# A change to a kernel

A Trainium2 kernel in Tile. Each change is traced through the code before it is run; then its result is given, and at the end why.

## The inputs

From the reference program:

~~~python
D_MODEL = 1024
BATCH = 1
SEQ = 1024
DEPTH = 2
HEAD_DIM = 64
ATTN_HEADS = 8
ATTN_KV_HEADS = 2
ATTN_GROUP = ATTN_HEADS // ATTN_KV_HEADS
WINDOW = 128
ATTN_BLOCK = 128
ROPE_THETA = 10000.0
RET_HEADS = 4
RET_DK = 64
RET_DV = 64
RET_CHUNK = 128
GLA_HEADS = 4
GLA_DK = 32
GLA_DV = 64
GLA_CHUNK = 64
GLA_GATE_RANK = 16
GLA_GATE_NORMALIZER = 16.0
EPS = 1e-6
ATTN_W = ATTN_HEADS * HEAD_DIM
RET_W = RET_HEADS * RET_DV
GLA_W = GLA_HEADS * GLA_DV
D_MIX = ATTN_W + RET_W + GLA_W
IN_SIZES = (
    ATTN_HEADS * HEAD_DIM, ATTN_KV_HEADS * HEAD_DIM, ATTN_KV_HEADS * HEAD_DIM, ATTN_W,
    RET_HEADS * RET_DK, RET_HEADS * RET_DK, RET_HEADS * RET_DV, RET_W,
    GLA_HEADS * GLA_DK, GLA_HEADS * GLA_DK, GLA_HEADS * GLA_DV, GLA_W,
    GLA_GATE_RANK,
)
D_IN = sum(IN_SIZES)
IN_SPLITS = [int(s) for s in np.cumsum(IN_SIZES)[:-1]]
kernel_name = "hymba_style_swa_retention_gla_hybrid"
_drawn_inputs = setup_inputs
def setup_inputs(seed: int = 0) -> dict:
    key = jax.random.key(seed)
    ks = jax.random.split(key, 16)
    f32 = jnp.float32
    x = jax.random.normal(ks[0], (BATCH, SEQ, D_MODEL), f32)
    c = jax.random.normal(ks[1], (BATCH, D_MODEL), f32)
    positions = jnp.broadcast_to(jnp.arange(SEQ, dtype=jnp.int32)[None, :], (BATCH, SEQ))
    w_mod = jax.random.normal(ks[2], (DEPTH, D_MODEL, 3 * D_MODEL), f32) * (0.5 * D_MODEL ** -0.5)
    b_mod = jax.random.normal(ks[3], (DEPTH, 3 * D_MODEL), f32) * 0.01
    pre_norm_gain = 1.0 + 0.02 * jax.random.normal(ks[4], (DEPTH, D_MODEL), f32)
    post_norm_gain = 1.0 + 0.02 * jax.random.normal(ks[5], (DEPTH, D_MODEL), f32)
    w_in = jax.random.normal(ks[6], (DEPTH, D_MODEL, D_IN), f32) * (D_MODEL ** -0.5)
    attn_sinks = 0.5 * jax.random.normal(ks[7], (DEPTH, ATTN_HEADS), f32)
    gla_gate_w = jax.random.normal(ks[8], (DEPTH, GLA_GATE_RANK, GLA_HEADS * GLA_DK), f32) * (GLA_GATE_RANK ** -0.5)
    gla_gate_b = 0.01 * jax.random.normal(ks[9], (DEPTH, GLA_HEADS * GLA_DK), f32)
    gla_norm_gain = 1.0 + 0.02 * jax.random.normal(ks[10], (DEPTH, GLA_DV), f32)
    w_out = jax.random.normal(ks[11], (DEPTH, D_MIX, D_MODEL), f32) * (D_MIX ** -0.5)
    return {"x": x, "c": c, "positions": positions, "w_mod": w_mod, "b_mod": b_mod,
            "pre_norm_gain": pre_norm_gain, "post_norm_gain": post_norm_gain, "w_in": w_in,
            "attn_sinks": attn_sinks, "gla_gate_w": gla_gate_w, "gla_gate_b": gla_gate_b,
            "gla_norm_gain": gla_norm_gain, "w_out": w_out}
def setup_inputs(seed=0):
    import zlib
    import numpy as np
    out = dict(_drawn_inputs(seed))
    spreads = {}
    factors = {'b_mod': 2.88,
     'pre_norm_gain': 3.588,
     'post_norm_gain': 6.445,
     'attn_sinks': 22.73,
     'gla_gate_b': 8.0,
     'gla_norm_gain': 8.0}
    for name, (base, spread) in spreads.items():
        noise = np.random.default_rng([zlib.crc32(name.encode()), seed]).standard_normal(out[name].shape)
        drawn = base * np.exp(spread * noise) if base else spread * noise
        out[name] = __import__('jax').numpy.asarray(drawn.astype(out[name].dtype))
    for name, factor in factors.items():
        out[name] = (out[name] * factor).astype(out[name].dtype)
    return out
~~~

## The kernel

This version passes the check below. Parts that the changes do not touch are left out, as marked.

~~~python
import math
from contextlib import ExitStack, contextmanager
import numpy as np
import concourse.bass as bass
import concourse.tile as tile
from concourse import bass_utils, mybir
from concourse._compat import with_exitstack
F32 = mybir.dt.float32
F32R = mybir.dt.float32r
I32 = mybir.dt.int32
AF = mybir.ActivationFunctionType
ALU = mybir.AluOpType
AX = mybir.AxisListType
P = 128
# ... lines 15 to 50 left out
def host_constants():
# ... lines 52 to 72 left out
    c["ones"] = np.ones((P, 4), f)
    r = np.ones((P, 256), f)
# ... lines 75 to 86 left out
    def add(self, name, on, run, after=(), take=(), give=(), rank=None, at=0.0, size=0):
        bias, e = TWEAK.get(str(name), (0.0, None))
        on = {e: on[e]} if e else on
        after = [a if isinstance(a, tuple) and isinstance(a[-1], float) else (a, 0.0) for a in after]
# ... lines 91 to 146 left out
def trunk(ctx: ExitStack, tc: tile.TileContext, ins, cst, out):
# ... lines 148 to 155 left out
    cp = ctx.enter_context(tc.tile_pool(name="const", bufs=1))
    bp = ctx.enter_context(tc.tile_pool(name="big", bufs=1))
    gp = ctx.enter_context(tc.tile_pool(name="work", bufs=2))
    skew(cp, "cpad", CPAD)
    skew(gp, "gpad", GPAD)
    ps = ctx.enter_context(tc.tile_pool(name="psum", bufs=3, space=bass.MemoryType.PSUM))
# ... lines 162 to 204 left out
    def mult(dst, lhsT, rhs, start, stop, cost=None):
        T.matmul(dst, lhsT, rhs, start=start, stop=stop)
        if cost is not None:
            clk[0] += cost
            return
        n = 1
        for d in rhs.shape[1:]:
            n *= d
        c = n / 2400.0
        if rhs.dtype == F32R:
            c = max(c, 0.107 if lhsT.shape[-1] > 64 else 0.055)
        else:
            c = max(4 * c, 0.21 if n > 2 else 0.03)
        clk[0] += c
# ... lines 219 to 293 left out
    ones = cload("ones", eng=A)
    allones = ones[:, 0:1].to_broadcast((P, P))
    pos_i = gp.tile([8, P], I32, tag="t1", name="posi", bufs=B1)
    A.dma_start(pos_i, pos_in.rearrange("o (t p) -> (o t) p", p=P))
    freq = cload("freq", eng=A)
    c_act = cp.tile([P, 8], F32, name="c_act")
    th0 = small(8)
    A.activation(th0, c_nat, AF.Tanh, scale=0.5)
    V.scalar_tensor_tensor(c_act, th0, 1.0, c_nat, ALU.add, ALU.mult)
    V.tensor_scalar(c_act, c_act, 0.5, None, ALU.mult)
    mhalf = cp.tile([P, 8], F32, name="mhalf")
    V.memset(mhalf, -0.5)
    xs = dr.tile([NT, P, D], F32, name="xs")
    mixS = dr.tile([NT, P, 2, KT, P], F32, name="mixS")
    mixF = dr.tile([NT, P, KT, P], F32, name="mixF")
    aoS = dr.tile([NT, P, 4, P], F32, name="aoS")
    sgS = dr.tile([NT, P, 256], F32, name="sgS")
    srS = dr.tile([NT, P, 256], F32, name="srS")
    twS = dr.tile([4, 4, P, 512], F32, name="twS")
    tabS = dr.tile([NP_, P, 2, 256], F32, name="tabS")
    modc = {}
    modg = {}
    def mod_rows(l, j, eng=nc.sync):
        rows = t1()[0:16, 0:P]
        eng.dma_start(rows[0:8, :], b_mod[l:l + 1, j * D:(j + 1) * D].rearrange("o (k p) -> (o k) p", p=P))
        eng.dma_start(rows[8:16, :], pre_g[l:l + 1, :].rearrange("o (k p) -> (o k) p", p=P))
        return rows
    def mod_rows_t(rows, pool=aux):
        pr = pool()
        transp(pr[:, 0:16], rows, ident[0:16, 0:16])
        rc = small(16)
        V.tensor_copy(rc, pr[:, 0:16])
        return rc
    def mod_cols(l, j, hh, pm, rc):
        res = modc[(l, j)]
        ks = slice(4 * hh, 4 * hh + 4)
        if j == 0:
            V.tensor_tensor(res[:, ks], pm[:, 0:4], rc[:, ks], ALU.add)
        else:
            col = small(4)
            V.tensor_tensor(col, pm[:, 0:4], rc[:, ks], ALU.add)
            V.scalar_tensor_tensor(res[:, ks], col, 1.0, rc[:, 8 + 4 * hh:12 + 4 * hh], ALU.add, ALU.mult)
    def mod_tile(l, j):
        modc[(l, j)] = cp.tile([P, KT], F32, name=nm(f"mod{j}"), tag=f"mod{j}")
    rc0 = []
    def mod_third(l, j):
        wv = w_mod[l].rearrange("(p k) n -> p k n", k=KT)
        if j < 2:
            mod_tile(l, j)
            rows = mod_rows(l, j)
            yield lat("mod1", l)
            rc = mod_rows_t(rows)
        else:
            res = cp.tile([P, D], F32, name=nm("modg"), tag="modg")
            modg[l] = res
        wts = []
        def part(hh, k):
            wt = stage()
            c0 = j * D + 512 * hh
            dma("lwm", wt, wv[:, k, c0:c0 + 512])
            return wt
        for hh in range(2):
            c0 = j * D + 512 * hh
            acc = gp.tile([P, 512], F32, tag="acc", name=nm("acc"), bufs=1)
            if j == 2:
                G.memset(acc, 0.0)
                nc.sync.dma_start(acc[0:1, :], b_mod[l:l + 1, c0:c0 + 512])
            for k in range(KT):
                if wts:
                    wt = wts.pop()
                else:
                    wt = part(hh, k)
                    yield lat("mod2", l)
                n = KT * hh + k + 1
                if n < 2 * KT:
                    wts.append(part(n // KT, n % KT))
                if k == 0 and j < 2:
                    V.tensor_scalar(acc, wt, c_act[:, k:k + 1], None, ALU.mult)
                else:
                    V.scalar_tensor_tensor(acc, wt, c_act[:, k:k + 1], acc, ALU.mult, ALU.add)
                if k < KT - 1:
                    yield lat("mod2", l)
            yield lat("mod3", l)
# ... lines 377 to 383 stand in the diff
            else:
                mult(pm, allones, acc, True, True)
                gain = stage()
                nc.sync.dma_start(gain, post_g[l:l + 1, 512 * hh:512 * hh + 512].to_broadcast((P, 512)))
                V.tensor_tensor(res[:, 512 * hh:512 * hh + 512], pm, gain, ALU.mult)
            yield lat("mod5", l)
        flag(("mod", l, j), lat("mod6", l))
    def mod_all(l, js, after=None):
        if after is not None:
            yield (0.0, after)
        else:
            yield L["ms"]
        for j in js:
            yield from mod_third(l, j)
    sincos = cp.tile([P, NT, 2, 64], F32, name="sincos")
    TWO_PI = 2.0 * math.pi
    def cw_consts(scale):
        rest = TWO_PI
        cs = []
        for _ in range(4):
            e = math.floor(math.log2(abs(rest))) if rest else 0
            q = 2.0 ** (e - 10)
            v = math.floor(rest / q) * q
            cs.append(v)
            rest -= v
        return [v * scale for v in cs]
    MAGIC = 1.5 * 2.0 ** 23
    posf = cp.tile([P, 8], F32, name="posf")
    def angle_steps(ang, nn):
        PIF = float(np.nextafter(np.float32(math.pi), np.float32(0)))
        def whole(scale):
            V.tensor_scalar(nn, ang, scale, MAGIC, ALU.mult, ALU.add)
        def turns():
            V.tensor_scalar(nn, nn, MAGIC, None, ALU.subtract)
        def less(cv):
            V.scalar_tensor_tensor(ang, nn, -cv, ang, ALU.mult, ALU.add)
        for n in (4096.0, 1.0):
            yield lambda n=n: whole(1.0 / (TWO_PI * n))
            yield turns
            for cv in cw_consts(n):
                yield lambda cv=cv: less(cv)
        yield lambda: V.tensor_scalar(ang, ang, PIF, -PIF, ALU.min, ALU.max)
    def tables_T():
        for p in range(NP_):
            yield L["tt1"]
            rep_ = t2()
            V.tensor_copy(rep_.rearrange("p (s t h k) -> p s t h k", s=2, t=2, h=4),
                          sincos[:, 2 * p:2 * p + 2, :, 0:32].rearrange("p t s k -> p s t k").unsqueeze(3)
                          .to_broadcast((P, 2, 2, 4, 32)))
            yield L["tt2"]
            pt = aux()
            for i in range(4):
                transp(pt[:, i * P:(i + 1) * P], rep_[:, i * P:(i + 1) * P], ident)
            tb = t2()
            A.activation(tb, pt, AF.Copy, scale=0.125)
            yield from pause("ya")
            nc.sync.dma_start(tabS[p], tb.rearrange("p (s n) -> p s n", s=2))
    gnc = cp.tile([P, DEPTH], F32, name="gnc")
    def unit(l, name):
        at = OUT_AT if name[0] == "o" else TURNED_AT if name in TURNED else PLAIN_AT
        return place(PLACE[l][name], at, 320 if name == ("gg" if l else "rq") else 256)
    queue, flying = [], []
    def convert():
        conv, st = flying.pop(0)
        conv(*st)
    def loader(l):
        while queue or flying:
            if queue:
                n, issue, conv = queue.pop(0)
                while flying and sum(len(s) for _, s in flying) + n > LAG + 1:
                    convert()
                flying.append((conv, issue()))
                yield L["ld1m"] if manual[0] else lat("ld1", l)
            else:
                convert()
                yield L["ld2m"] if manual[0] else lat("ld2", l)
        loading[0] = False
    loading = [False]
    def drain():
        while queue:
# ... lines 464 to 477 left out
    def load(l, name, first=None, kcs=range(KT // 2), later=False):
# ... lines 479 to 492 left out
        def conv(kc, st, sg=None):
# ... lines 494 to 499 left out
            elif first is not None:
# ... lines 501 to 620 left out
    def project(dst, l, t, w, n=256, ks=range(KT)):
        if ks[-1] == KT - 1:
            await_flag(("hT", l, t))
        c = slice((t % 2) * P, (t % 2) * P + P)
# ... lines 625 to 672 left out
    def modulated(l, t, j, x, by, lo_by):
# ... lines 674 to 676 left out
        for k in range(4):
            kt = 4 * j + k
            ks = slice(k * P, (k + 1) * P)
# ... lines 680 to 686 left out
        for i, h_ in enumerate(hf):
            ks = slice(2 * i, 2 * i + 2) if by == "S" else slice(0, 4)
            hv = h_.rearrange("p (k n) -> p k n", k=4)[:, ks]
            ko = slice(4 * j + ks.start, 4 * j + ks.stop)
# ... lines 691 to 751 left out
    for a in ORDER:
# ... lines 753 to 755 left out
        elif a[0] == "q":
# ... lines 757 to 775 left out
    def first_gates():
# ... lines 777 to 818 left out
        def rows_out(i):
            def run(e, u):
                if ("rs", i) not in cell:
                    cell[("rs", i)] = t2()
                c = slice(256 * u, 256 * u + 256)
# ... lines 824 to 826 left out
        def rows_turned(i):
            def run():
                cell[("rt", i)] = aux()
                for b in range(4):
                    bs = slice(b * P, (b + 1) * P)
# ... lines 832 to 837 left out
        def rows_end(i):
            ks, gs = slice(2 * i, 2 * i + 2), slice(8 + 2 * i, 10 + 2 * i)
# ... lines 840 to 872 left out
        def norm(t, after=(), at_=0.0):
# ... lines 874 to 891 left out
        def modulate(p, i):
            ks = slice(2 * i, 2 * i + 2)
            cuts = ((0, P), (P, 2 * P)) if (p, i) == (0, 0) else ((0, 2 * P),)
            def mod(e, c0, c1):
# ... lines 896 to 898 left out
                for u in range(2):
                    kt, c = 2 * i + u, slice(256 * u + c0, 256 * u + c1)
# ... lines 901 to 939 left out
        def gate_product(t, i):
            c = slice((t % 2) * P, (t % 2) * P + P)
# ... lines 942 to 970 left out
                V.tensor_tensor(ga[:, 1], cell[("pm", t)][:, 256:272], f(ga[:, 0]), ALU.subtract)
# ... lines 972 to 1095 left out
        sn, cs = sincos[:, :, 0, :], sincos[:, :, 1, :]
        def sines(e):
            rv = ang[0].rearrange("p (t k) -> p t k", t=NT)
            A.activation(cs, rv, AF.Sin, scale=0.5)
            A.activation(sn, rv, AF.Sin)
        def cosine(e):
            V.scalar_tensor_tensor(cs, cs, -2.0, cs, ALU.mult, ALU.mult)
            V.tensor_scalar(cs, cs, 1.0, None, ALU.add)
# ... lines 1104 to 1106 left out
        def gw_load(l):
            if not gwf:
                gwf.append(t1())
            c = slice(P * l, P * l + P)
# ... lines 1111 to 1153 left out
    stR = cp.tile([P, 2, P], F32, name="stR")
    stG = cp.tile([P, 4, 64], F32, name="stG")
    stC = cp.tile([P, 64], F32, name="stC")
    gz = {}
    def gla_tiles():
        for b in range(2):
# ... lines 1160 to 1164 left out
            else:
                gz["sc"] = [z_[:, 1024 * j:1024 * j + 1024].rearrange("p (c h q) -> p c h q", c=2, h=4)
                            for j in range(2)]
    def rotary(dst, src, nh, t, kind):
        s4 = src.rearrange("p (h c k) -> p h c k", h=nh, c=2)
        sn = sincos[:, t, 0, kind * 32:kind * 32 + 32]
        cs = sincos[:, t, 1, kind * 32:kind * 32 + 32]
# ... lines 1172 to 1174 left out
        V.tensor_tensor(d4, s4, cs.unsqueeze(1).unsqueeze(1).to_broadcast((P, nh, 2, 32)), ALU.mult)
# ... lines 1176 to 1203 left out
    def attn_rot(l, hf, g, w_):
        sn, cs = t2(), t2()
        for s, d in ((0, sn), (1, cs)):
# ... lines 1207 to 1209 left out
        for c in range(2):
            pm = mm()
            project_T(pm, l, hf, w_, c * P)
            V.tensor_tensor(u[c], pm, cs, ALU.mult)
# ... lines 1214 to 1234 left out
    def attn_two(l, ts, g, q):
# ... lines 1236 to 1245 left out
        for t in ts:
            pss[t] = [aux(), aux()]
            n = P if t == 0 else 2 * P
            cols = slice((t + 1) * P - n, (t + 1) * P)
            for j in range(2):
                qc = slice(P * (t % 4), P * (t % 4) + P)
                for i, (a, b) in enumerate(PASSES):
                    for r in range(2):
                        rr = slice(64 * r, 64 * r + 64)
# ... lines 1255 to 1293 left out
        po = aux()
        for i, t in enumerate(ts):
            for q_, (vt, pvv) in enumerate(mv[t]):
                for r in range(2):
                    mult(po[64 * r:64 * r + 64, 256 * i:256 * i + 256].rearrange("p (j n) -> p j n", j=2),
                         vt[:, 64 * r:64 * r + 64], h4(pvv)[:, r:4:2, :], q_ == 0, q_ == len(mv[t]) - 1, 0.215)
        ao = t2()
        copy("aoc", ao, po)
# ... lines 1302 to 1304 left out
    def store_mix(l, ts, kt0, src):
        def cols(d, *i):
            return d[(slice(ts[0], ts[1] + 1), slice(None)) + i].rearrange("t p k q -> p t k q")
        def four(x):
            return x.rearrange("p (t k q) -> p t k q", t=2, k=2)
        if l == DEPTH - 1 and ts[0] >= PLAIN:
            mf = t2()
            copy("mf", mf, src)
            dma("smh", cols(mixF, slice(kt0, kt0 + 2)), four(mf))
# ... lines 1314 to 1316 left out
        dma("smh", cols(mixS, 0, slice(kt0, kt0 + 2)), four(f(mh)))
        dma("sml", cols(mixS, 1, slice(kt0, kt0 + 2)), four(f(ml)))
    def head_norm_gate(l, ts, po, gate, scale, eps, kt0):
# ... lines 1320 to 1322 left out
        A.activation(sq, po, AF.Square)
# ... lines 1324 to 1328 left out
        V.tensor_tensor(heads(g1), heads(po), r.unsqueeze(2).to_broadcast((P, 8, 64)), ALU.mult)
# ... lines 1330 to 1361 left out
        yield lat("gz1", l)
        if t >= 4:
            yield (0.0, ("z", l, 0))
        pt = aux()
        transp(pt[0:48, 0:P], f(ga).rearrange("p a n -> p (a n)"), ident)
        A.activation(gat[l][0:48, (t % 4) * P:(t % 4 + 1) * P], pt[0:48, 0:P], AF.Copy)
        flag(("ga", l, t), lat("gz2", l))
    las = {}
    def gla_z(l, i):
        z = aux()
        mult(z, gwt[:, l, :], gat[l], True, True)
        flag(("z", l, i))
        return z
    def gla_abs(z):
        e, la = t2(), t2()
        A.activation(e, z, AF.Abs)
        V.tensor_scalar(la, z, 0.0, None, ALU.min)
        return e, la
    absz = {}
    def gla_log(l, i):
        if (l, i) not in absz:
            for t in range(4 * i, 4 * i + 4):
                yield (0.0, ("ga", l, t))
            yield (0.0, "gwt")
            absz[(l, i)] = gla_abs(gla_z(l, i))
        e, la = absz[(l, i)]
        A.activation(e, e, AF.Exp, scale=-1.0)
        yield from pause("yt")
        A.activation(e, e, AF.Ln, bias=1.0)
        yield from pause("ya")
        V.tensor_tensor(la, la, e, ALU.subtract)
        V.tensor_scalar(la, la, 1.0 / 16.0, None, ALU.mult)
        las[(l, i)] = la
        flag(("la", l, i), lat("gl1", l))
    dec = {}
    def b32(ap):
        return ap.rearrange("p (b i) -> p b i", i=32)
    def b16(ap):
        return ap.rearrange("p (m i) -> p m i", i=16)
    def cb32(ap):
        return ap.rearrange("p (c b i) -> p c b i", c=2, i=32)
    def gla_decays(l, p):
        yield (0.0, ("la", l, p // 2))
        if p > 0:
            yield (0.0, ("dec0", l, p - 1))
        la = las[(l, p // 2)][:, 256 * (p % 2):256 * (p % 2) + 256]
        lc, bc = t1(), t1()
        dA, dB, dC = t2(), t2(), t2()
        g = gp.tile([P, 2, 25], F32, tag="gs", name=nm("gs"), bufs=2)
        bw = dA[:, 0:256]
        V.tensor_scalar(lc, la, LOG_CLAMP, None, ALU.max)
        G.memset(g, 0.0)
        V.tensor_tensor_scan(bw, rmask, la, 0.0, ALU.mult, ALU.add)
        V.tensor_tensor_scan(bc, rmask, lc, 0.0, ALU.mult, ALU.add)
        ends = b32(bw)[:, :, 31:32]
        V.tensor_tensor(b32(dA[:, 256:512]), ends.to_broadcast((P, 8, 32)), b32(bw), ALU.subtract)
        yield lat("gda", l)
        mid = gp.tile([P, 32], F32, tag="mid", name=nm("mid"), bufs=1)
        V.scalar_tensor_tensor(mid, lc[:, 4::8], 0.5, bc[:, 3::8], ALU.mult, ALU.add)
        V.tensor_tensor(dB[:, 0:256].rearrange("p (b i) -> p b i", i=8), bc.rearrange("p (b i) -> p b i", i=8),
                        mid.unsqueeze(2).to_broadcast((P, 32, 8)), ALU.subtract)
        half = b32(bw)[:, :, 15:16].to_broadcast((P, 8, 16))
        eng("ak0").tensor_tensor(dC[:, 0:128].rearrange("p (m i) -> p m i", i=8),
                                 mid[:, 0::2].unsqueeze(2).to_broadcast((P, 16, 8)), b16(bc)[:, :, 0:8], ALU.subtract)
        eng("ak1").tensor_tensor(b16(dC[:, 128:256]), b32(bw)[:, :, 16:32], half, ALU.subtract)
        eng("ak2").tensor_tensor(b16(dC[:, 256:384]), half, b32(bw)[:, :, 0:16], ALU.subtract)
        eng("ak3").tensor_tensor(b16(dB[:, 256:512]), mid[:, 1::2].unsqueeze(2).to_broadcast((P, 16, 16)), b16(bc),
                                 ALU.subtract)
        yield lat("gdb", l)
        B4 = cb32(bw)[:, :, :, 31]
        V.tensor_copy(g[:, :, 8:19:5], B4[:, :, 1:4])
        V.tensor_tensor(g[:, :, 12:18:5], g[:, :, 8:14:5], B4[:, :, 2:4], ALU.add)
        V.tensor_tensor(g[:, :, 16:17], g[:, :, 12:13], B4[:, :, 3:4], ALU.add)
        for c in range(2):
            V.tensor_tensor_scan(g[:, c, 21:25], ones[:, 0:4], B4[:, c], 0.0, ALU.mult, ALU.add)
        yield lat("gdc", l)
        A.activation(g, g, AF.Exp)
        A.activation(dA, dA, AF.Exp)
        A.activation(dB, dB, AF.Exp)
        A.activation(dC[:, 0:384], dC[:, 0:384], AF.Exp)
# ... lines 1442 to 1447 stand in the diff
            yield (0.0, ("core", l, p - 1))
        dA, dB, dC, g = dec[(l, p)]
        flag(("dec0", l, p))
        kxz, kdz, scz = gz["kx"], gz["kd"], gz["sc"][p % 2]
        q, k = qk[:, 0:256], qk[:, 256:512]
        a1, ad = t2(), t2()
        V.tensor_tensor(a1, qk, dA, ALU.mult)
        V.tensor_tensor(ad, qk, dB, ALU.mult)
        q1, k1 = a1[:, 0:256], a1[:, 256:512]
        yield lat("gca", l)
        eng("kd0").tensor_tensor(b16(kdz[:, 0])[:, :, 0:8], b16(k)[:, :, 0:8],
                                 dC[:, 0:128].rearrange("p (m i) -> p m i", i=8), ALU.mult)
        eng("kd1").tensor_tensor(b32(kdz[:, 1])[:, :, 0:16], b32(k)[:, :, 0:16], b16(dC[:, 256:384]), ALU.mult)
        eng("kd2").tensor_tensor(b16(kdz[:, 2, 0:128]), b32(q)[:, :, 16:32], b16(dC[:, 128:256]), ALU.mult)
        def grown(i, at, src, by):
            d = kxz[:, i].rearrange("p c (b i) -> p c b i", i=32)[:, :, at]
            n = d.shape[2]
            eng(f"kx{i}").tensor_tensor(d, cb32(src)[:, :, at], by.unsqueeze(3).to_broadcast((P, 2, n, 32)), ALU.mult)
        grown(3, slice(0, 4), k1, g[:, :, 16:20])
        grown(2, slice(2, 4), q1, g[:, :, 3:14:10])
        grown(0, slice(0, 2), k1, g[:, :, 8:10])
        copy("kx1", kxz[:, 1].rearrange("p c (b i) -> p c b i", i=32)[:, :, 0:4:2], cb32(k1)[:, :, 0:4:2])
        yield lat("gcb", l)
        qb = t1()
        eng("qb").tensor_tensor(cb32(qb), cb32(q1), g[:, :, 20:24].unsqueeze(3).to_broadcast((P, 2, 4, 32)), ALU.mult)
        yield lat("gc2", l)
        pt = aux()
        for c in range(2):
            transp(pt[:, c * P:(c + 1) * P], kxz[:, 3, c], ident)
        kbn = t1()
        A.activation(kbn, pt[:, 0:256], AF.Copy)
        for c in range(2):
            while opened[0] > 1:
                yield 0.2
            sp = [aux() for _ in range(4)]
            hold[0] = turn_of[0]
            cs, ms = slice(P * c, P * c + P), slice(8 * c, 8 * c + 8)
# ... lines 1485 to 1503 stand in the diff
            for h in range(4):
                d, z_ = sp[h], scz[:, c, h]
                A.activation(z_[0:64, 32:P], d[0:64, 160:256], AF.Copy)
                V.copy_predicated(z_, mask2[:, 0:P], d[:, 0:P])
                copy("gcx", z_[64:96, 96:P], d[64:96, 256:288])
                V.copy_predicated(b32(z_)[:, :, 16:32], mask2[:, P:P + 4].unsqueeze(2).to_broadcast((P, 4, 16)),
                                  b16(d[:, 288:352]))
            yield lat("gc3", l)
        yield lat("gc4", l)
        both_ = aux()
        opened[0] += 1
        for c in range(2):
            t = 2 * p + c
            v = vs[c]
            if c:
                yield lat("gc6", l)
            if t > 0:
# ... lines 1521 to 1530 stand in the diff
                    mult(pst[32 * h:32 * h + 32, 0:64], kbn[:, c * P + 32 * h:c * P + 32 * h + 32],
                         v[:, 64 * h:64 * h + 64], True, True, 0.03)
                V.scalar_tensor_tensor(stC, stC, g[:, c, 24:25], pst[:, 0:64], ALU.mult, ALU.add)
                eng("stx").tensor_tensor(stG, stC.unsqueeze(1).to_broadcast((P, 4, 64)),
                                         hmask.unsqueeze(2).to_broadcast((P, 4, 64)), ALU.mult)
                flag(("stG", l, t + 1), lat("gc5", l))
        opened[0] -= 1
        flag(("core", l, p))
        job(gla_out(l, (2 * p, 2 * p + 1), both_))
    def gla_out(l, ts, po):
        yield from head_norm_gate(l, ts, po, gates_of(sgS, ts, "lsg"), 1.0 / 64.0, EPS, 6)
    def ret_rot(t, src, dec_):
        r = t1()
        rotary(r, src, 4, t, 1)
        eng("rdec").tensor_tensor(h4(r), h4(r), dec_.unsqueeze(2).to_broadcast((P, 4, 64)), ALU.mult)
        return r
    def ret_two(l, ts, qkv):
        yield lat("rc1", l)
        tts = {}
        for t in ts:
            q, k, v = qkv[t]
            pt = aux()
            for j in range(2):
                transp(pt[:, j * P:(j + 1) * P], q[:, j * P:(j + 1) * P], ident)
                transp(pt[:, (2 + j) * P:(3 + j) * P], k[:, j * P:(j + 1) * P], ident)
            tts[t] = t2()
            copy("rT", tts[t], pt)
        yield lat("rc2", l)
        sp = [aux(), aux()]
        for i, t in enumerate(ts):
# ... lines 1561 to 1568 stand in the diff
            for c in range(2):
                V.tensor_tensor(h4(scs[t])[:, c:4:2], sp[c][:, 256 * i:256 * i + 256].rearrange("p (h q) -> p h q", h=2),
                                causal.unsqueeze(1).to_broadcast((P, 2, P)), ALU.mult)
        yield lat("rc3", l)
        both_ = aux()
        opened[0] += 1
        for i, t in enumerate(ts):
            if t > 0:
                yield (0.0, ("stR", l, t))
            _, k, v = qkv[t]
# ... lines 1579 to 1598 stand in the diff
        job(ret_out(l, ts, both_))
    def ret_out(l, ts, po):
        yield from head_norm_gate(l, ts, po, gates_of(srS, ts, "lsr"), 4.0 / 64.0, 4.0 * EPS, 4)
    def y_half(l, t, nh, mixt, ss, yg):
        pm = mm()
        w0, w1 = used(l, f"o{2 * nh}"), used(l, f"o{2 * nh + 1}")
        accum(pm.rearrange("p (s n) -> p s n", s=2),
              lambda a, k: mixt[:, a, k, :], lambda b, k: both(w0[:, b, k, 0:256], w1[:, b, k, 0:256]))
        A.activation(yg, pm, AF.Square, accum_out=ss[:, nh:nh + 1])
        V.tensor_tensor(yg, pm, modg[l][:, 512 * nh:512 * nh + 512], ALU.mult)
    def y_last(l, mixt, ss, yg):
        s3 = small(3)
        for u in range(2):
            pm = mm()[:, 0:256]
            w = used(l, f"o{2 + u}")
            accum(pm, lambda a, k: mixt[:, a, k, :], lambda b, k: w[:, b, k, 0:256])
            c = slice(256 * u, 256 * u + 256)
            A.activation(yg[:, c], pm, AF.Square, accum_out=s3[:, u:u + 1])
            if u == 0:
                V.tensor_tensor(s3[:, 2:3], ss[:, 0:1], s3[:, 0:1], ALU.add)
                V.tensor_tensor(yg[:, c], pm, modg[l][:, 512 + 256 * u:768 + 256 * u], ALU.mult)
        r = rstd2(s3[:, 1:3])
        V.tensor_tensor(yg[:, c], pm, modg[l][:, 768:1024], ALU.mult)
        return r
    def load_mix(l, t):
        if t < 2:
            await_flag(("s", l, 1, t))
        for k in range(4):
            await_flag(("mix1", l, t, k))
        for kt0 in (4, 6):
            await_flag(("mix", l, t, kt0))
        mixt = mix_tile()
        for a in range(2):
            dma("lmix", f(mixt[:, a]), mixS[t, :, a])
        return mixt
    def finish(l, t, ss, yg, r=None):
        r = rstd2(ss) if r is None else r
        xt = [t2(), t2()]
        for j in range(2):
            sl = slice(512 * j, 512 * j + 512)
            dma("lx", xt[j], x_in[0, t * P:(t + 1) * P, sl] if l == 0 else xs[t, :, sl])
            V.scalar_tensor_tensor(xt[j], yg[j], r, xt[j], ALU.mult, ALU.add)
            dma("sx", out[0, t * P:(t + 1) * P, sl] if l == DEPTH - 1 else xs[t, :, sl], xt[j])
        yield lat("fin1", l)
        if l + 1 < DEPTH:
            yield from pre(l + 1, t, xt)
    def need_mix(l, t):
        for k in range(4):
            await_flag(("mix1", l, t, k))
        for kt0 in (4, 6):
            await_flag(("mix", l, t, kt0))
    def mpart(t, c):
        x = t2()
        dma("lmix", x.rearrange("p (k q) -> p k q", k=4), mixF[t, :, 4 * c:4 * c + 4, :])
        return x
    def slots(b):
        return b[:, :, 0:4, :], b[:, :, 4:8, :]
    class Two:
        def __init__(self, ab):
            self.ab = ab
        def __getitem__(self, i):
            return self.ab[i[1]][i[2] // 2][i[0], i[2] % 2, i[3]]
    def mix_ahead(m):
        l = DEPTH - 1
        for t in range(2):
            for k in range(4):
                yield (0.0, ("mix1", l, t, k))
            for kt0 in (4, 6):
                yield (0.0, ("mix", l, t, kt0))
        yield L["ma"]
        for t in range(2):
            m[t] = load_mix(l, t)
        flag("ahead")
    def last_output(l, ahead):
        gcol = [modg[l][:, 0:512], modg[l][:, 512:1024]]
        def kept():
            return gp.tile([P, 4, 129], F32, tag="smx", name=nm("kept"), bufs=SMB).rearrange("p h q -> p (h q)")[:, 0:512]
        def waste():
            return gp.tile([P, 512], F32, tag="acc", name=nm("sq"), bufs=1)
        def add(dst, bank, s):
            V.tensor_tensor(dst, bank, s, ALU.add)
        yg, ss = {}, {}
        def summed(t, nh, bank, s, c=slice(0, 512), i=None):
# ... lines 1682 to 1688 left out
            def rest():
# ... lines 1690 to 1693 left out
                yield L[("u2h" if c != slice(0, 512) else "u2") + z]
# ... lines 1695 to 1697 left out
        def end(t, n=2):
            z = "z" if n == 3 else "y" if t == NT - 2 else ""
            xt = [t2(), t2()]
            for j in range(2):
                sl = slice(512 * j, 512 * j + 512)
# ... lines 1703 to 1790 left out
        def prod(dst, a, name, start=True, stop=True, c=slice(0, 512)):
# ... lines 1792 to 1829 left out
        for p in range(1, NP_):
# ... lines 1831 to 1876 left out
            h0, h1 = slice(0, 256), slice(256, 512)
# ... lines 1878 to 1888 left out
    def layer(l):
# ... lines 1890 to 1927 left out
        G.memset(stR, 0.0)
# ... lines 1929 to 2004 left out
        def rows(d, hf, *i):
            return d[(slice(4 * hf, 4 * hf + 4), slice(None)) + i].rearrange("t p q -> p t q")
        def gate(g, hf, kk, pm):
# ... lines 2008 to 2021 left out
            ts = ms = slice(0, 4)
            if l == DEPTH - 1:
                t0 = max(PLAIN - 4 * hf, 0)
                if t0 < 4:
                    dma("sm0", rows(mixF, hf, k)[:, t0:4], tiles(ao, slice(t0, 4)))
                ts = slice(0, min(t0 + 1, 4)) if t0 else slice(0, 4, 2)
                ms = slice(0, 2) if few else ts
# ... lines 2029 to 2034 left out
        for hf in range(2):
            for g in range(2):
                attn_rot(l, hf, g, used(l, f"aq{g}"))
                pump()
                if hf:
                    if l == DEPTH - 1 and g == 0:
                        sw_first("W00")
                    elif l == DEPTH - 1:
# ... lines 2043 to 2152 left out
~~~

## The check

Each version is built for the chip and then run in the instruction-level simulator with its race detector on. The run must end, and the outputs must be finite and agree with the reference within bounds. A version can fail by a data race, a semaphore race, a deadlock, NaN or inf, wrong values, a read of memory that it has not written, or a refusal by the build. The simulator fills memory that was never written with NaN and refuses most reads of bytes that still belong to an earlier tile. Tile gives a tile its slot at its first write; tiles of one tag take their slots in the order in which the code first writes them, while other ready work may be reordered; a deadlock over slots is found when the kernel is built. The race detector takes semaphore waits and drains, with what follows from them, as order. Queue order serves between TensorE's matmuls and transposes, except in the row-tile case below; on another engine it does not order a compute instruction's write after an earlier compute instruction's read, whatever the distance. It also counts as data races, when nothing orders them, two engines on one PSUM bank and 32-partition quadrant, reads included; two matmuls from different row tiles of one tiling mode into one bank and quadrant; and two Pool instructions in which different Q7 cores both read or both write the same 16 partitions, the cores being counted from each operand's start partition. A wait on an engine's compute instruction covers its earlier compute instructions. Most reads of SBUF or PSUM bytes last written under another tensor's name are refused, padding included.

## Change 1, to the kernel above

~~~diff
--- before.py
+++ after.py
@@ -377,7 +377,9 @@
             pm = aux()
             if j < 2:
                 for b in range(4):
-                    mult(pm[:, b:b + 1], acc[:, b * P:(b + 1) * P], ones[:, 0:1], True, True)
+                    for u in range(2):
+                        o = slice(64 * u, 64 * u + 64)
+                        mult(pm[o, b:b + 1], acc[:, b * P:(b + 1) * P][:, o], ones[:, 0:1], True, True, 0.105)
                 mod_cols(l, j, hh, pm, rc)
                 if j == 0:
                     flag(("modh", l, hh), lat("mod4", l))
@@ -1442,6 +1444,7 @@
         dec[(l, p)] = (dA, dB, dC, g)
         flag(("dec", l, p), lat("gd3", l))
     QSC = 32.0 ** -0.5
+    TILE = 0.042
     def gla_core(l, p, qk, vs):
         yield (lat("gc1", l), ("dec", l, p))
         if p:
@@ -1485,19 +1488,20 @@
             q8 = b16(ad[:, 0:256])[:, ms]
             for i in range(5):
                 for h in range(4):
-                    r = slice(32 * h, 32 * h + 32)
-                    d = sp[h]
-                    if i == 0:
-                        mult(d[:, 192:256], kxz[r, 0, c], kxz[r, 2, c, 64:128], True, True, 0.061)
-                    elif i == 1:
-                        mult(d[:, 160:352].rearrange("p (b i) -> p b i", i=96)[:, :, 0:32], kxz[r, 1, c],
-                             cb32(q1)[r, c, 1:4:2], True, True, 0.061)
-                    elif i == 2:
-                        mult(d[:, 288:352], kdz[r, 1, cs], kdz[r, 2, 64 * c:64 * c + 64], True, True, 0.061)
-                    else:
-                        mult(b16(d[:, 0:P])[:, :, 8 * (i - 3):8 * (i - 3) + 8],
-                             (kdz[:, 0], ad[:, 256:512])[i - 3][r, cs], q8[r, :, 8 * (i - 3):8 * (i - 3) + 8],
-                             True, True, 0.061)
+                    for u in range(2 if i else 1):
+                        r, o = slice(32 * h, 32 * h + 32), slice(64 * u, 64 * u + 64)
+                        d = sp[h][o]
+                        if i == 0:
+                            mult(d[:, 192:256], kxz[r, 0, c, o], kxz[r, 2, c, 64:128], True, True, TILE)
+                        elif i == 1:
+                            mult(d[:, 160 + 96 * u:192 + 96 * u], kxz[r, 1, c, o], cb32(q1)[r, c, 1 + 2 * u], True, True,
+                                 TILE)
+                        elif i == 2:
+                            mult(d[:, 288:352], kdz[r, 1, cs][:, o], kdz[r, 2, 64 * c:64 * c + 64], True, True, TILE)
+                        else:
+                            e = slice(8 * (i - 3), 8 * (i - 3) + 8)
+                            mult(b16(d[:, 0:P])[:, :, e], (kdz[:, 0], ad[:, 256:512])[i - 3][r, cs][:, o], q8[r, :, e],
+                                 True, True, TILE)
                 if i == 1 or i == 3:
                     yield lat("gcs", l)
             hold[0] = None
@@ -1521,10 +1525,14 @@
                 yield (0.0, ("stG", l, t))
             po = both_[:, 256 * c:256 * c + 256]
             if t > 0:
-                mult(po, qb[:, c * P:(c + 1) * P], stG.rearrange("p h d -> p (h d)"), True, False)
+                for u in range(2):
+                    o = slice(64 * u, 64 * u + 64)
+                    mult(po[o], qb[:, c * P:(c + 1) * P][:, o], stG.rearrange("p h d -> p (h d)"), True, False, 0.215)
             for h in range(4):
-                mult(po[:, 64 * h:64 * h + 64], scz[:, c, h], v[:, 64 * h:64 * h + 64],
-                     t == 0, t == 0 or h == 3)
+                for u in range(2):
+                    o = slice(64 * u, 64 * u + 64)
+                    mult(po[o, 64 * h:64 * h + 64], scz[:, c, h, o], v[:, 64 * h:64 * h + 64],
+                         t == 0, t == 0 or h == 3, 0.105)
             if t < NT - 1:
                 pst = aux()
                 for h in range(4):
@@ -1561,8 +1569,10 @@
             for h in range(4):
                 r = slice(64 * (h % 2), 64 * (h % 2) + 64)
                 c = (h // 2) * P
-                mult(sp[h % 2][:, 256 * i + c:256 * i + c + P], tts[t][r, 256 + c:256 + c + P], tts[t][r, c:c + P],
-                     True, True)
+                for u in range(2):
+                    o = slice(64 * u, 64 * u + 64)
+                    mult(sp[h % 2][o, 256 * i + c:256 * i + c + P], tts[t][r, 256 + c:256 + c + P][:, o],
+                         tts[t][r, c:c + P], True, True, 0.105)
         scs = {}
         for i, t in enumerate(ts):
             scs[t] = t2()
@@ -1579,20 +1589,25 @@
             qT, sc = tts[t], scs[t]
             po = both_[:, 256 * i:256 * i + 256]
             for j in range(2):
-                if t > 0:
-                    mult(po[:, j * P:(j + 1) * P], qT[:, j * P:(j + 1) * P], stR[:, j, :], True, False)
+                for u in range(2 if t > 0 else 0):
+                    o = slice(64 * u, 64 * u + 64)
+                    mult(po[o, j * P:(j + 1) * P], qT[:, j * P:(j + 1) * P][:, o], stR[:, j, :], True, False, 0.11)
                 for h in (2 * j, 2 * j + 1):
-                    mult(po[:, 64 * h:64 * h + 64], sc[:, h * P:(h + 1) * P], v[:, 64 * h:64 * h + 64],
-                         t == 0, t == 0 or h % 2 == 1)
+                    for u in range(2):
+                        o = slice(64 * u, 64 * u + 64)
+                        mult(po[o, 64 * h:64 * h + 64], sc[:, h * P:(h + 1) * P][:, o], v[:, 64 * h:64 * h + 64],
+                             t == 0, t == 0 or h % 2 == 1, 0.105)
             if t < NT - 1:
                 pst = aux()
-                for j in range(2):
-                    mult(pst[:, j * P:(j + 1) * P], k[:, j * P:(j + 1) * P], v[:, j * P:(j + 1) * P], True, True)
+                for h in range(4):
+                    e = slice(64 * h, 64 * h + 64)
+                    mult(pst[64 * (h % 2):64 * (h % 2) + 64, 64 * (h // 2):64 * (h // 2) + 64], k[:, e], v[:, e], True,
+                         True, 0.06)
                 for c in range(2):
                     r = slice(64 * c, 64 * c + 64)
                     blk = stR[r, :, 64 * c:64 * c + 64]
                     V.tensor_tensor(blk, blk,
-                                    pst[r, 0:256].rearrange("p (j n) -> p j n", j=2)[:, :, 64 * c:64 * c + 64], ALU.add)
+                                    pst[r, 0:P].rearrange("p (j n) -> p j n", j=2), ALU.add)
                 V.tensor_tensor(stR, stR, cdt.unsqueeze(2).to_broadcast((P, 2, P)), ALU.mult)
                 flag(("stR", l, t + 1), lat("rc4", l))
         opened[0] -= 1
~~~

### Trace

1. Hunks in order.
- `mod_third`: the column-sum matmul into `pm[:, b:b + 1]` (pool `aux`) is split into two output halves `o` = 0:64, 64:128.
- `TILE = 0.042`: a cost constant passed to `mult`, which only adds it to `clk[0]`.
- `gla_core` scores: five groups into banks `sp[h]`, split by `o`. Group 0 writes only half 0, and group 1 writes one 32-column block per half.
- `gla_core` output: the `qb`/`stG` and `scz`/`v` products into `po` are split by `o`.
- `ret_two` scores into `sp[h % 2]`: split by `o`.
- `ret_two` output into `po`: split by `o`. The state product `pst` is repacked from 256 to 128 columns, and its reader changes.
No tile, tag, pool or DMA is added, so no space sum is needed.

2. `mod_third`. `acc[:, b*P:(b+1)*P][:, o]` is [128, 64] and `ones[:, 0:1]` is [128, 1], so the output `pm[o, b:b + 1]` is [64, 1]. For b=0, u=0 the result is partitions 0–63 of column 0. For b=3, u=1 it is partitions 64–127 of column 3. `mod_cols` reads `pm[:, 0:4]`, and all 128 × 4 elements are written. Every matmul has `True, True`, so each overwrites its own elements. The Trainium skill, "TensorE: Matmul & The Clock Gate", requires the column tile to match the output's start partition at 0/32/64/96. Starts 0 and 64 qualify.

3. GLA scores: what is read. For each head `d` the unchanged reader takes:
- `d[0:64, 160:256]`
- `d[:, 0:P]`
- `d[64:96, 256:288]`
- `d[:, 288:352]`

4. GLA scores: what is now written. Is any read byte left unwritten?
- i=0, `range(1)`: partitions 0:64, columns 192:256.
- i=1, u=0: partitions 0:64, columns 160:192.
- i=1, u=1: partitions 64:128, columns 256:288.
- i=2: both halves, columns 288:352.
- i=3 and i=4: both halves, `e` = 0:8 then 8:16 of each of 8 groups of 16, which is columns 0:128.
The first read is covered by i=1 u=0 plus i=0, since 160:192 and 192:256 join. The third read lies inside i=1 u=1. The second and fourth are full on both halves. The dropped regions are `[64:128, 160:256]` and `[0:64, 256:288]`, and none of the four reads enters them. Nothing stale is read.

5. GLA scores: values. The old i=1 view had b=0 at columns 160:192 and b=1 at 160+96 = 256:288, fed by `cb32(q1)[r, c, 1:4:2]`, that is blocks 1 and 3. The new code uses column 160+96u with block 1+2u: u=0 gives 160 with block 1, u=1 gives 256 with block 3. The pairing is the same. Output partition m comes from column m of the stationary operand, so slicing it by `o` yields the same rows. `kxz[r, 0, c, o]` with o=0:64 reads exactly what `grown(0, slice(0, 2), ...)` writes, blocks 0–1. `kxz[r, 1, c, o]` reads a subset of the old operand.

6. GLA scores: row tiles and banks. Head h uses rows 32h:32h+32 and only bank `sp[h]`, four live tiles from `aux()`. Each bank therefore receives one row tile, h=0 at row 0 through h=3 at row 96. The two halves of one head differ in column tile and land in quadrants 0–1 and 2–3. The listed race needs different row tiles in one bank and quadrant, and `d = sp[h][o]` with `r` tied to the same h excludes it. Tile shapes are 32×64, at positions (32h, 0) and (32h, 64).

7. GLA output, accumulation bits. The Trainium skill, "PSUM — Partial Sum Buffer", says a first matmul clears the written-bits of the whole bank on the quadrants it writes, leaving data alone. Does u=1's `start=True` wipe u=0's group?
- t=1 (c=1, columns 256:512): u=0 clears quadrants 0–1 and sets columns 256:512 there. u=1 clears quadrants 2–3 only and sets the same columns.
- The h loop then runs with `t == 0` false and adds on each half where the bits are set.
- t=0: each matmul starts and overwrites its own [64, 64] block.
- t=2 (c=0) and t=7 (c=1) follow the t=1 pattern. For c=1 the clear arrives after c=0's group has issued all its matmuls, and that page states matmuls complete in program order.
Halves are in disjoint quadrants, so the sums hold. Stop is set at h=3 on both halves.

8. Retention scores. h=0: rows 0:64, bank `sp[0]`, c=0. h=1: rows 64:128, `sp[1]`. h=2: rows 0:64, `sp[0]`, c=128. h=3: rows 64:128, `sp[1]`, c=128. Row tile and bank both follow `h % 2`, so each bank sees one row tile. Both u halves are written, and the reader `sp[c][:, 256*i:256*i + 256]` finds all 128 partitions filled.

9. Retention output. For t=0, `range(0)` skips the state product, and every h, u matmul starts. For t=1, j=0: both halves start on columns 0:128 of `po`, then h=0 and h=1 add, with stop at h=1. For j=1 both halves start again and clear the bank's bits, but j=0's four adding matmuls have already been issued before them. h=2 and h=3 add onto columns 128:256. All operands span 128 rows, a single row tile.

10. Retention state. The old `pst[:, jP:(j+1)P]` held k-block j against v-block j. The reader took rows 64c:64c+64 and columns jP+64c onward, which is k of head 2j+c against v of head 2j+c. New placement:
- h=0: partitions 0:64, columns 0:64.
- h=1: partitions 64:128, columns 0:64.
- h=2: partitions 0:64, columns 64:128.
- h=3: partitions 64:128, columns 64:128.
The reader `pst[r, 0:P].rearrange("p (j n) -> p j n", j=2)` is [64, 2, 64], with element (c, j) at partition half c and column 64j, which is head 2j+c. It matches `blk = stR[r, :, 64c:64c+64]`, also [64, 2, 64]. All of `pst[:, 0:128]` is written. The instruction has one PSUM input, and it starts on the same partition as `blk`.

11. Neighbours on TensorE. The added matmuls sit beside other matmuls and transposes, and queue order serves within a row tile. The `aux()` call count is unchanged at every site, and no `yield`, flag or wait is removed.

12. Costs. The new values move `clk[0]` and so the interleaving of the generators, which decides when `aux`, `t1` and `t2` slots are first written. The lines that define `aux`, `t1`, `t2` and the pump are left out. The printed guards `while opened[0] > 1` and `hold[0] = turn_of[0]` stand unchanged.

13. Weighing. No printed line gives a certain fault: coverage closes in step 4, bit handling in steps 7 and 9, indexing in steps 5 and 10. The riskiest new access is the read `d[0:64, 160:256]` after group 0 shrank to one half, closed by `d[:, 192:256]` and `d[:, 160 + 96 * u:192 + 96 * u]` on `sp[h][o]` with u=0. A slot deadlock from the changed interleaving remains possible but is not shown by the printed code. The forecast is a pass.

Verdict before the run: it passes the check (chance of passing: 80 in 100).

### Result

The version passed the check.

## Why change 1 passed

A near version read memory that it had not written, or went out of bounds:

~~~text
RuntimeError: Attempt to read data for psum tensor aux_410_2569 (id: 114) accessed memory that's potentially conflicting with
  - aux_378_2366 (line 178, id: 106)
~~~

From that version to this one:

~~~diff
--- before.py
+++ after.py
@@ -1498,10 +1498,9 @@
                                  TILE)
                         elif i == 2:
-                            mult(d[:, 288 + 32 * u:320 + 32 * u], kdz[r, 1, cs][:, o],
-                                 kdz[r, 2, 64 * c + 32 * u:64 * c + 32 * u + 32], True, True, TILE)
+                            mult(d[:, 288:352], kdz[r, 1, cs][:, o], kdz[r, 2, 64 * c:64 * c + 64], True, True, TILE)
                         else:
                             e = slice(8 * (i - 3), 8 * (i - 3) + 8)
-                            mult(b16(d[:, 0:P])[:, 4 * u:4 * u + 4, e], (kdz[:, 0], ad[:, 256:512])[i - 3][r, cs][:, o],
-                                 q8[r, 4 * u:4 * u + 4, e], True, True, TILE)
+                            mult(b16(d[:, 0:P])[:, :, e], (kdz[:, 0], ad[:, 256:512])[i - 3][r, cs][:, o], q8[r, :, e],
+                                 True, True, TILE)
                 if i == 1 or i == 3:
                     yield lat("gcs", l)
~~~

The weakest place is the GLA score banks `sp[h]`, fresh tiles from `aux()`. The stated check decides the case: most reads of bytes that still belong to an earlier tile are refused.

Two readers take whole rectangles on all 128 partitions: `V.copy_predicated(z_, mask2[:, 0:P], d[:, 0:P])` and the predicated copy from `b16(d[:, 288:352])`. This version fills both, because `d[:, 288:352]` and `b16(d[:, 0:P])[:, :, e]` are written at full width for each half `o`. Groups 0 and 1 could shrink, since their readers take only `d[0:64, 160:256]` and `d[64:96, 256:288]`.

The near version wrote only the diagonal blocks. With `[:, 4 * u:4 * u + 4, e]`, half u covers columns 64u:64u+64, so `[0:64, 64:128]` and `[64:128, 0:64]` stay unwritten. With `288 + 32 * u:320 + 32 * u`, `[0:64, 320:352]` and `[64:128, 288:320]` stay unwritten.

Its message reports a read of PSUM tile `aux_410_2569` conflicting with `aux_378_2366`, which fits bytes left by an earlier `aux` tile. The message names no instruction. The refused read is likely the copy from `d[:, 0:P]`, which comes first on VectorE. The same readers stand in the kernel before the change, where full-width, full-partition matmuls protected them. Whether `mask2` would discard those elements on a chip is not run, and its contents are not printed.

The trace in hindsight. Step 4 decided it: it matched the four reads of step 3 against the new writes and found `d[:, 0:P]` and `d[:, 288:352]` filled on both halves, the coverage the near version lacked. Step 13 named `d[0:64, 160:256]` as the riskiest read; the near version broke at the writes behind the two full-partition predicated reads instead. Step 6 took a separate bank for each `aux()` tile without the left-out definition of `aux`. Step 12 rested on the left-out definitions of `aux`, `t1` and `t2` and the pump and said so. The pass settles the slot-deadlock doubt of steps 12 and 13 for this build.

To carry over. When matmuls into a fresh PSUM tile are split or narrowed, list every later read of that tile by partitions and columns and confirm that each element is still written. Count a `copy_predicated` source as read over its whole access pattern, not only where the mask is expected to select.
